# Slot counts for the norm-statistic tiles, and group checking in the seven-product input projection of a two-layer trunk kernel

A Trainium2 kernel in Tile, reviewed for correctness before it was run.

## The reference

~~~python
import jax, jax.numpy as jnp
from jax import lax
import numpy as np
D_MODEL = 1024
BATCH = 1
SEQ = 2048
DEPTH = 2
N_MIXERS = 2
N_LAYERS_A = (DEPTH + 1) // 2
N_LAYERS_B = DEPTH // 2
MIX_WIDTH = D_MODEL
CONV_WIDTH = 3
CONV_GROUPS = 8
POOL_WINDOWS = (2, 4, 8, 16)
N_POOL_GROUPS = len(POOL_WINDOWS)
POOL_GROUP_DIM = MIX_WIDTH // N_POOL_GROUPS
PLE_DIM = 256
EPS = 1e-6
kernel_name = "hybrid_shortconv_pool_ple_trunk"
def rmsnorm(x, g):
    xf = x.astype(jnp.float32)
    r = lax.rsqrt(jnp.mean(xf * xf, axis=-1, keepdims=True) + EPS)
    return (xf * r).astype(x.dtype) * g
def causal_conv3(u, w):
    s = u.shape[1]
    up = jnp.pad(u, ((0, 0), (CONV_WIDTH - 1, 0), (0, 0)))
    return up[:, 0:s] * w[0] + up[:, 1:s + 1] * w[1] + up[:, 2:s + 2] * w[2]
def short_conv_mixer(h, w_in, w_conv, w_out):
    proj = h @ w_in
    b_g, c_g, v, z = jnp.split(proj, 4, axis=-1)
    y = b_g * causal_conv3(c_g * v, w_conv)
    return (jax.nn.silu(z) * y) @ w_out
def causal_window_mean(u, window):
    s = u.shape[1]
    cs = jnp.cumsum(u.astype(jnp.float32), axis=1)
    csp = jnp.pad(cs, ((0, 0), (window, 0), (0, 0)))
    win_sum = csp[:, window:window + s] - csp[:, 0:s]
    count = jnp.minimum(jnp.arange(1, s + 1, dtype=jnp.float32), float(window))
    return (win_sum / count[None, :, None]).astype(u.dtype)
def pool_mixer(h, w_in, w_grp, scale, w_out):
    proj = h @ w_in
    u, z = jnp.split(proj, 2, axis=-1)
    bsz, s, _ = u.shape
    u4 = u.reshape(bsz, s, N_POOL_GROUPS, POOL_GROUP_DIM)
    pooled = jnp.stack([causal_window_mean(u4[:, :, g], w) for g, w in enumerate(POOL_WINDOWS)], axis=2)
    d = pooled - u4
    mixed = jnp.einsum('bsgc,gcd->bsgd', d, w_grp).reshape(bsz, s, MIX_WIDTH) * scale
    return (jax.nn.silu(z) * mixed) @ w_out
def setup_inputs(seed: int = 0) -> dict:
    key = jax.random.key(seed)
    ks = jax.random.split(key, 16)
    f32 = jnp.float32
    E, D, G = MIX_WIDTH, D_MODEL, POOL_GROUP_DIM
    nrm = lambda k, shape, fan_in: jax.random.normal(k, shape, f32) * (fan_in ** -0.5)
    gain = lambda k, shape: 1.0 + 0.02 * jax.random.normal(k, shape, f32)
    return {
        "x": jax.random.normal(ks[0], (BATCH, SEQ, D), f32),
        "p": jax.random.normal(ks[1], (DEPTH, BATCH, SEQ, PLE_DIM), f32),
        "norm_mix": gain(ks[2], (DEPTH, D)),
        "a_w_in": nrm(ks[3], (N_LAYERS_A, D, 4 * E), D),
        "a_w_conv": nrm(ks[4], (N_LAYERS_A, CONV_WIDTH, E), CONV_WIDTH),
        "a_w_out": nrm(ks[5], (N_LAYERS_A, E, D), E),
        "b_w_in": nrm(ks[6], (N_LAYERS_B, D, 2 * E), D),
        "b_w_grp": nrm(ks[7], (N_LAYERS_B, N_POOL_GROUPS, G, G), G),
        "b_scale": gain(ks[8], (N_LAYERS_B, E)),
        "b_w_out": nrm(ks[9], (N_LAYERS_B, E, D), E),
        "ple_norm": gain(ks[10], (DEPTH, D)),
        "ple_w_gate": nrm(ks[11], (DEPTH, D, D), D),
        "ple_w_proj": nrm(ks[12], (DEPTH, PLE_DIM, D), PLE_DIM),
        "final_norm": gain(ks[13], (D,)),
    }
def reference(x, p, norm_mix, a_w_in, a_w_conv, a_w_out, b_w_in, b_w_grp, b_scale, b_w_out,
              ple_norm, ple_w_gate, ple_w_proj, final_norm):
    h = x
    for i in range(DEPTH):
        hn = rmsnorm(h, norm_mix[i])
        j = i // N_MIXERS
        if i % N_MIXERS == 0:
            h = h + short_conv_mixer(hn, a_w_in[j], a_w_conv[j], a_w_out[j])
        else:
            h = h + pool_mixer(hn, b_w_in[j], b_w_grp[j], b_scale[j], b_w_out[j])
        gate = jax.nn.sigmoid(rmsnorm(h, ple_norm[i]) @ ple_w_gate[i])
        h = h + gate * (p[i] @ ple_w_proj[i])
    return rmsnorm(h, final_norm)
_drawn_inputs = setup_inputs
def setup_inputs(seed=0):
    import zlib
    import numpy as np
    out = dict(_drawn_inputs(seed))
    spreads = {}
    factors = {'b_scale': 25.352, 'ple_norm': 29.417, 'final_norm': 7.523}
    for name, (base, spread) in spreads.items():
        noise = np.random.default_rng([zlib.crc32(name.encode()), seed]).standard_normal(out[name].shape)
        drawn = base * np.exp(spread * noise) if base else spread * noise
        out[name] = __import__('jax').numpy.asarray(drawn.astype(out[name].dtype))
    for name, factor in factors.items():
        out[name] = (out[name] * factor).astype(out[name].dtype)
    return out
~~~

## The kernel before

This version deadlocked:

~~~text
DeadlockException: Deadlock detected!
Tile h_7162 (needed by I-7163, InstDMACopy from kernel.py::376) is waiting for a slot of tag 'h' (without tag= or offset=, a tile's tag is its name) of pool 'hp' (bufs=10); all of that tag's slots are held by h_5081, h_5083, h_5085, h_5087, h_5089, h_5091, h_5093, h_5095, h_7152, h_7157.
Tile rb_7040 (needed by I-7041, InstTensorCopy from kernel.py::239) is waiting for a slot of tag 'rb' (without tag= or offset=, a tile's tag is its name) of pool 'st' (bufs=2); all of that tag's slots are held by rb_6720, rb_6855.
Tile mm_7113 (needed by I-7138, InstMatmult from kernel.py::164) is waiting for a slot of tag 'mm' (without tag= or offset=, a tile's tag is its name) of pool 'pm' (bufs=7); all of that tag's slots are held by mm_6955, mm_6956, mm_7012, mm_7013, mm_7067, mm_7068, mm_7112.
Tile w_7251 (needed by I-7252, InstTensorCopy from kernel.py::84) is waiting for a slot of tag 'w' (without tag= or offset=, a tile's tag is its name) of pool 'wring' (bufs=4); all of that tag's slots are held by w_7064, w_7109, w_7199, w_7204.
Tile raw_7554 (needed by I-7555, InstDMACopy from kernel.py::79) is waiting for a slot of tag 'raw' (without tag= or offset=, a tile's tag is its name) of pool 'rawp' (bufs=4); all of that tag's slots are held by raw_7247, raw_7249, s12_7339, s34_7385.
If the tiles on a line above must be live at the same time, raise bufs= for their tag or give some of them another tag.
[cut]
~~~

~~~python
from contextlib import ExitStack
import concourse.bass as bass
import concourse.tile as tile
from concourse import mybir
from concourse._compat import with_exitstack
from concourse.bass_utils import run_bass_kernel_spmd as _run
from concourse.masks import make_identity
F32 = mybir.dt.float32
BF16 = mybir.dt.bfloat16
F32R = mybir.dt.float32r
AF = mybir.ActivationFunctionType
ALU = mybir.AluOpType
P = 128
D = 1024
S = 2048
T = 512
KT = D // P
NCH = S // T
PLE = 256
EPS = 1e-6
WINDOWS = (2, 4, 8, 16)
HALO = 15
G_MIX, G_PLE, G_FIN, C_CONV, C_SCALE, C_INV = 0, 16, 32, 40, 64, 72
NPAR = C_INV + HALO
W_AIN = 0
W_AOUT = 32
W_GATE = (40, 50)
W_BZ = 60
W_BOUT = 68
W_UT = 76
W_GRP = 84
LOOK = 3
NWARM = 10
FOLD_AT = {1: 2, 5: 3}
HK = D // 2
LAG = 3
@with_exitstack
def trunk_kernel(ctx: ExitStack, tc: tile.TileContext, xT, pT, wts, par, out):
    nc = tc.nc
    const = ctx.enter_context(tc.tile_pool(name="const", bufs=1))
    wring = ctx.enter_context(tc.tile_pool(name="wring", bufs=4))
    rawp = ctx.enter_context(tc.tile_pool(name="rawp", bufs=4))
    acts = ctx.enter_context(tc.tile_pool(name="acts", bufs=28))
    hp = ctx.enter_context(tc.tile_pool(name="hp", bufs=10))
    wk = ctx.enter_context(tc.tile_pool(name="wk", bufs=10))
    st = ctx.enter_context(tc.tile_pool(name="st", bufs=2))
    pm = ctx.enter_context(tc.tile_pool(name="pm", bufs=7, space=bass.MemoryType.PSUM))
    pst = ctx.enter_context(tc.tile_pool(name="pst", bufs=1, space=bass.MemoryType.PSUM))
    dram = ctx.enter_context(tc.tile_pool(name="dram", bufs=1, space=bass.MemoryType.DRAM))
    def wtile():
        return wk.tile([P, 528], F32, tag="wk", name="wk")
    par_sb = const.tile([P, NPAR], F32, name="par_sb")
    nc.sync.dma_start(out=par_sb, in_=par)
    def pcol(c):
        return par_sb[:, c:c + 1]
    ident2 = const.tile([P, 2, P], F32, name="ident2")
    for b in range(2):
        make_identity(nc, ident2[:, b, :])
    fold8 = const.tile([P, 8, 64], F32, name="fold8")
    for b in range(8):
        nc.gpsimd.tensor_tensor(out=fold8[:, b, :], in0=ident2[:, 0, 0:64], in1=ident2[:, 1, 64:128], op=ALU.add)
    ones_f = const.tile([P, 1], F32, name="ones_f")
    nc.vector.memset(ones_f, 1.0)
    ones_s = const.tile([P, P], F32, name="ones_s")
    nc.vector.memset(ones_s, 1.0)
    ones_r = const.tile([P, P], F32R, name="ones_r")
    nc.vector.tensor_copy(out=ones_r, in_=ones_s)
    nhalf = const.tile([P, 8], F32, name="nhalf")
    nc.vector.memset(nhalf, -0.5)
    uh = const.tile([P, KT, 2], F32, name="uh")
    nc.vector.memset(uh, 0.0)
    qh = const.tile([P, KT, HALO], F32, name="qh")
    nc.vector.memset(qh, 0.0)
    wcomb = [dram.tile([P, KT, P], F32, name=f"wcomb{j}", tag=f"wcomb{j}") for j in range(KT)]
    y_dram = [dram.tile([P, T], F32, name=f"ydr{j}", tag=f"ydr{j}") for j in range(2 * KT)]
    def load_raw(raw, src, parts=1):
        n = D // parts
        for i in range(parts):
            nc.sync.dma_start(out=raw[:, i * n:(i + 1) * n], in_=src[:, i * n:(i + 1) * n])
    def split_raw(raw, hi, lo, parts=1, eng=nc.vector, n=D):
        n = n // parts
        for i in range(parts):
            c = slice(i * n, (i + 1) * n)
            nc.scalar.copy(out=hi[:, c], in_=raw[:, c])
            eng.tensor_tensor(out=lo[:, c], in0=raw[:, c], in1=hi[:, c].bitcast(F32), op=ALU.subtract)
        return hi, lo
    def wpair(pool, tag):
        w = pool.tile([P, 2, D], F32R, tag=tag, name="w")
        return w[:, 0, :], w[:, 1, :]
    sums = {}
    def load_sums(pair, part):
        if part == 0:
            raw1 = rawp.tile([P, D], F32, tag="raw", name="raw")
            load_raw(raw1, wts[W_AIN + 2 * pair])
            raw2 = rawp.tile([P, D], F32, tag="raw", name="raw")
            load_raw(raw2, wts[W_AIN + 2 * pair + 1])
            sums[pair] = raw1, raw2
            return split_raw(raw1, *wpair(wring, "w"))
        raw1, raw2 = sums[pair][:2]
        if part == 1:
            s12 = rawp.tile([P, D], F32, tag="raw", name="s12")
            nc.vector.tensor_tensor(out=s12[:, :HK], in0=raw2[:, :HK], in1=raw2[:, HK:], op=ALU.add)
            nc.vector.tensor_tensor(out=s12[:, HK:], in0=s12[:, :HK], in1=raw1[:, :HK], op=ALU.subtract)
            sums[pair] = raw1, raw2, s12
            return split_raw(s12, *wpair(wring, "w"))
        if part == 2:
            s34 = rawp.tile([P, D], F32, tag="raw", name="s34")
            nc.vector.tensor_tensor(out=s34[:, :HK], in0=raw1[:, :HK], in1=raw2[:, :HK], op=ALU.subtract)
            nc.vector.tensor_tensor(out=s34[:, HK:], in0=raw1[:, HK:], in1=sums[pair][2][:, HK:], op=ALU.subtract)
            return split_raw(s34, *wpair(wring, "w"))
        hi, lo = wpair(wring, "w")
        split_raw(raw2[:, HK:], hi[:, :HK], lo[:, :HK], n=HK)
        return hi, lo
    def load_granule(key):
        kind, idx = key
        if kind == "sum":
            return load_sums(*idx)
        raw = rawp.tile([P, D], F32, tag="raw", name="raw")
        if kind == "comb":
            load_raw(raw, wcomb[idx].rearrange("p k e -> p (k e)"))
        else:
            load_raw(raw, pT[idx] if kind == "p" else wts[idx])
        if kind in ("p", "pt"):
            hi, lo = (new_act().rearrange("p a t -> p (a t)") for _ in range(2))
        else:
            hi, lo = wpair(wring, "w")
        return split_raw(raw, hi, lo)
    order = []
    def gate_order(layer, ch):
        base = W_GATE[layer]
        r = [("p", layer * NCH + ch)]
        for h in range(2):
            r += [("pt", base + 8 + h)] + [("w", base + 4 * h + o) for o in range(4)]
        return r
    for ch in range(NCH):
        if ch % 2 == 0:
            order += [("sum", (i, part)) for i in range(16) for part in range(4)]
        for i in range(8):
            order.append(("w", W_AOUT + i))
            if ch == 0 and i in FOLD_AT:
                g = FOLD_AT[i]
                order += [("pt", W_GRP + 1)] if g == 2 else []
                order += [("w", W_UT + 2 * g), ("w", W_UT + 2 * g + 1)]
        order += gate_order(0, ch)
        for j in range(KT):
            order += [("comb", j), ("w", W_BZ + j)]
        order += [("w", W_BOUT + i) for i in range(8)]
        order += gate_order(1, ch)
    loaded = []
    pos = [0]
    look = [LOOK]
    def prefetch(upto):
        while len(loaded) < len(order) and len(loaded) <= upto:
            loaded.append(load_granule(order[len(loaded)]))
    def next_granule(key):
        prefetch(pos[0] + look[0])
        assert order[pos[0]] == key, (order[pos[0]], key)
        w = loaded[pos[0]]
        pos[0] += 1
        return w
    def mm(ps, w, col, act, first, last):
        wh, wl = w[0][:, col:col + P], w[1][:, col:col + P]
        ah, al = act
        nc.tensor.matmul(out=ps, lhsT=wh, rhs=ah, start=first, stop=False)
        nc.tensor.matmul(out=ps, lhsT=wh, rhs=al, start=False, stop=False)
        nc.tensor.matmul(out=ps, lhsT=wl, rhs=ah, start=False, stop=last)
    hooks = []
    def nop(*_):
        pass
    def psum():
        return pm.tile([P, T], F32, tag="mm", name="mm")
    def dense_w(w, a, c0=0, c1=T, ps=None):
        ps = psum() if ps is None else ps
        for k in range(KT):
            mm(ps, w, k * P, (a[k][:, 0, c0:c1], a[k][:, 1, c0:c1]), k == 0, k == KT - 1)
        if hooks:
            hooks.pop(0)()
        return ps
    def dense(key, a):
        return dense_w(next_granule(key), a)
    def new_act():
        return acts.tile([P, 2, T], F32R, tag="act", name="act")
    def split_act(y):
        a = new_act()
        nc.scalar.copy(out=a[:, 0, :], in_=y)
        nc.vector.tensor_tensor(out=a[:, 1, :], in0=y, in1=a[:, 0, :].bitcast(F32), op=ALU.subtract)
        return a
    def split_scaled(h, gcol):
        a = new_act()
        nc.scalar.activation(out=a[:, 0, :], in_=h, func=AF.Copy, scale=pcol(gcol))
        nc.vector.scalar_tensor_tensor(out=a[:, 1, :], in0=h, scalar=pcol(gcol), in1=a[:, 0, :].bitcast(F32),
                                       op0=ALU.mult, op1=ALU.subtract)
        return a
    class Stat:
        def __init__(self, n=T):
            self.cols = n
            self.nb = n // P
            self.acc = st.tile([P, T], F32, tag="acc", name="acc")
            self.n = 0
            self.rb = None
        def add(self, h, eng=None, sq_eng=None):
            acc = self.acc[:, :self.cols]
            if self.n == 0:
                nc.scalar.activation(out=acc, in_=h, func=AF.Square)
            else:
                sq = wtile()[:, :self.cols]
                if sq_eng is None:
                    nc.scalar.activation(out=sq, in_=h, func=AF.Square)
                else:
                    sq_eng.tensor_tensor(out=sq, in0=h, in1=h, op=ALU.mult)
                (eng or nc.gpsimd).tensor_tensor(out=acc, in0=acc, in1=sq, op=ALU.add)
            self.n += 1
        def fin1(self):
            hi = st.tile([P, T], F32R, tag="dg", name="acc_hi")
            nc.scalar.copy(out=hi, in_=self.acc)
            lo = st.tile([P, T], F32R, tag="dg", name="acc_lo")
            nc.vector.tensor_tensor(out=lo, in0=self.acc, in1=hi.bitcast(F32), op=ALU.subtract)
            tot = pst.tile([P, 8, 64], F32, tag="st", name="tot")
            for i, part in enumerate((hi, lo)):
                nc.tensor.matmul(out=tot.rearrange("p a b -> p (a b)"), lhsT=ones_r, rhs=part,
                                 start=i == 0, stop=i == 1)
            own = wtile()[:, :T].rearrange("p (a b) -> p a b", b=64)
            nc.vector.tensor_tensor(out=own, in0=tot, in1=fold8, op=ALU.mult)
            ms = st.tile([P, 8], F32, tag="ms8", name="ms8")
            nc.vector.tensor_reduce(out=ms, in_=own, axis=mybir.AxisListType.X, op=ALU.add)
            nc.vector.tensor_scalar(out=ms, in0=ms, scalar1=1.0 / D, scalar2=EPS, op0=ALU.mult, op1=ALU.add)
            r = st.tile([P, 8], F32, tag="r8", name="r8")
            nc.gpsimd.tensor_tensor(out=r, in0=ms, in1=nhalf, op=ALU.pow)
            rs = st.tile([P, 8], F32R, tag="rs", name="rs")
            nc.vector.tensor_copy(out=rs, in_=r)
            nc.vector.tensor_tensor(out=rs[64:, :], in0=r[64:, :], in1=rs[64:, :].bitcast(F32), op=ALU.subtract)
            self.dg = st.tile([P, 8, 64], F32R, tag="dg", name="dg")
            nc.vector.tensor_tensor(out=self.dg, in0=fold8, in1=rs.bitcast(F32).unsqueeze(2).to_broadcast([P, 8, 64]),
                                    op=ALU.mult)
        def fin2(self):
            bc = pst.tile([P, T], F32, tag="st", name="bc")
            nc.tensor.matmul(out=bc, lhsT=ones_r, rhs=self.dg.rearrange("p a b -> p (a b)"), start=True, stop=True)
            self.rb = st.tile([P, T], F32, tag="rb", name="rb")
            nc.scalar.copy(out=self.rb, in_=bc)
        def fin_fast(self):
            nb = self.nb
            tot = pst.tile([P, T], F32, tag="st", name="tot")
            for b in range(nb):
                nc.tensor.matmul(out=tot[:, b:b + 1], lhsT=self.acc[:, b * P:(b + 1) * P], rhs=ones_f,
                                 start=True, stop=True)
            ms = st.tile([P, 4], F32, tag="ms", name="ms")
            nc.vector.tensor_scalar(out=ms[:, :nb], in0=tot[:, 0:nb], scalar1=1.0 / D, scalar2=EPS,
                                    op0=ALU.mult, op1=ALU.add)
            r = st.tile([P, 4], F32, tag="r", name="r")
            nc.gpsimd.tensor_tensor(out=r[:, :nb], in0=ms[:, :nb], in1=nhalf[:, :nb], op=ALU.pow)
            dg = st.tile([P, 4, P], F32, tag="dg", name="dg")
            nc.vector.tensor_tensor(out=dg[:, :nb, :], in0=ident2[:, :nb, :],
                                    in1=r[:, :nb].unsqueeze(2).to_broadcast([P, nb, P]), op=ALU.mult)
            bc = pst.tile([P, T], F32, tag="st", name="bc")
            nc.tensor.matmul(out=bc[:, :self.cols], lhsT=ones_s, rhs=dg[:, :nb, :].rearrange("p a b -> p (a b)"),
                             start=True, stop=True)
            return bc[:, :self.cols]
    def load_x(ch):
        hs = []
        for k in range(KT):
            h = hp.tile([P, T], F32, tag="h", name="h")
            nc.sync.dma_start(out=h, in_=xT[ch, :, k, :])
            hs.append(h)
        return hs
    def norm_tile(h, k, rb, eng):
        hn = wtile()[:, :T]
        eng.tensor_tensor(out=hn, in0=h, in1=rb, op=ALU.mult)
        return split_scaled(hn, G_MIX + k)
    def fold(g, wg, u):
        for half in range(2):
            both = rawp.tile([P, 2, 4, P], F32, tag="raw", name="wc")
            for kk in range(4):
                k = half * 4 + kk
                ps = pm.tile([P, 2, P], F32, tag="mm", name="mm")
                for c in range(2):
                    col = ((g % 2) * 2 + c) * PLE
                    mm(ps.rearrange("p a b -> p (a b)"), u[c], k * P,
                       (wg[0][:, col:col + PLE], wg[1][:, col:col + PLE]), c == 0, c == 1)
                nc.scalar.copy(out=both[:, :, kk, :], in_=ps)
            for i in range(2):
                nc.sync.dma_start(out=wcomb[2 * g + i][:, half * 4:half * 4 + 4, :], in_=both[:, i, :, :])
    def product(ps, w, col, x, first):
        for kk in range(4):
            mm(ps, w, col + kk * P, (x[kk][:, 0, :], x[kk][:, 1, :]), first and kk == 0, kk == 3)
    def copied(ps):
        c = wtile()[:, :T]
        nc.scalar.copy(out=c, in_=ps)
        return c
    def added(ps, c):
        o = wtile()[:, :T]
        nc.vector.tensor_tensor(out=o, in0=ps, in1=c, op=ALU.add)
        return o
    def pair_of(i, X):
        pa, pb = psum(), psum()
        w = next_granule(("sum", (i, 0)))
        product(pa, w, 0, X["x11"], True)
        product(pb, w, HK, X["x21"], True)
        c1 = copied(pa)
        m1 = added(pb, c1)
        w = next_granule(("sum", (i, 1)))
        product(pa, w, HK, X["t2"], False)
        c2 = copied(pa)
        pc = psum()
        product(pc, w, 0, X["t1"], True)
        c5 = copied(pc)
        w = next_granule(("sum", (i, 2)))
        product(pa, w, 0, X["t3"], False)
        n2 = added(pa, c5)
        product(pc, w, HK, X["x22"], False)
        m2 = added(pc, c2)
        w = next_granule(("sum", (i, 3)))
        product(pa, w, 0, X["t4"], False)
        if hooks:
            hooks.pop(0)()
        return m1, m2, pa, n2
    def mixer_a(sc, X):
        ys = []
        for j in range(KT):
            cs1, cs2, v1, v2 = pair_of(2 * j, X)
            us = []
            for t, (c, v) in enumerate(((cs1, v1), (cs2, v2))):
                u = wtile()
                nc.gpsimd.tensor_copy(out=u[:, 0:2], in_=uh[:, j, :] if t == 0 else us[0][:, T:T + 2])
                nc.vector.tensor_tensor(out=u[:, 2:2 + T], in0=v, in1=c, op=ALU.mult)
                us.append(u)
            if sc == 0:
                nc.gpsimd.tensor_copy(out=uh[:, j, :], in_=us[1][:, T:T + 2])
            cvs = []
            for u in us:
                cv = wtile()
                nc.scalar.activation(out=cv[:, :T], in_=u[:, 0:T], func=AF.Copy, scale=pcol(C_CONV + j))
                for t in (1, 2):
                    nc.vector.scalar_tensor_tensor(out=cv[:, :T], in0=u[:, t:t + T],
                                                   scalar=pcol(C_CONV + 8 * t + j),
                                                   in1=cv[:, :T], op0=ALU.mult, op1=ALU.add)
                cvs.append(cv)
            z1, z2, b1, b2 = pair_of(2 * j + 1, X)
            for t, (z, b) in enumerate(((z1, b1), (z2, b2))):
                cv = cvs[t][:, :T]
                zs = wtile()[:, :T]
                nc.scalar.activation(out=zs, in_=z, func=AF.Sigmoid)
                nc.vector.tensor_tensor(out=zs, in0=z, in1=zs, op=ALU.mult)
                nc.vector.tensor_tensor(out=cv, in0=cv, in1=zs, op=ALU.mult)
                if t == 0:
                    y = hp.tile([P, T], F32, tag="h", name="y")
                    nc.vector.tensor_tensor(out=y, in0=b, in1=cv, op=ALU.mult)
                    ys.append(y)
                else:
                    nc.vector.tensor_tensor(out=cv, in0=b, in1=cv, op=ALU.mult)
                    nc.sync.dma_start(out=y_dram[sc * KT + j], in_=cv)
        return ys
    def later_half(sc, j):
        y = wtile()[:, :T]
        nc.sync.dma_start(out=y, in_=y_dram[sc * KT + j])
        return split_act(y)
    NAMES = ("x11", "x21", "t2", "x22", "t1", "t3", "t4")
    def combos(n11, n12, n21, n22):
        yield split_act(n11)
        yield split_act(n21)
        nc.vector.tensor_tensor(out=n12, in0=n22, in1=n12, op=ALU.subtract)
        nc.vector.tensor_tensor(out=n11, in0=n12, in1=n11, op=ALU.add)
        yield split_act(n11)
        yield split_act(n22)
        nc.vector.tensor_tensor(out=n22, in0=n22, in1=n11, op=ALU.subtract)
        yield split_act(n22)
        yield split_act(n12)
        nc.vector.tensor_tensor(out=n21, in0=n21, in1=n11, op=ALU.subtract)
        yield split_act(n21)
    def normed(x, k, rb, eng):
        n = wtile()[:, :T]
        nc.scalar.activation(out=n, in_=x, func=AF.Copy, scale=pcol(G_MIX + k))
        eng.tensor_tensor(out=n, in0=n, in1=rb, op=ALU.mult)
        return n
    def load_one(ch, k):
        h = hp.tile([P, T], F32, tag="h", name="h")
        nc.sync.dma_start(out=h, in_=xT[ch, :, k, :])
        return h
    def build(X, sc, kk, rbs, eng):
        n = [[normed(load_one(2 * sc + t, 2 * kk + r), 2 * kk + r, rbs[t], eng) for t in range(2)] for r in range(2)]
        for name, op in zip(NAMES, combos(n[0][0], n[0][1], n[1][0], n[1][1])):
            X[name].append(op)
    def mixer_b(ch, a, s, extra):
        ys = []
        hooks.extend([s.fin1, nop, s.fin2])
        held = []
        for j in range(KT):
            held.append((j, dense(("comb", j), a), dense(("w", W_BZ + j), a)))
            if s.rb is None:
                continue
            for args in held:
                ys.append(mixer_b_tile(ch, s.rb, *args))
                extra(args[0])
            held = []
        return ys
    def mixer_b_tile(ch, rb, j, q_ps, z_ps):
        w = WINDOWS[j // 2]
        q = wtile()
        nc.gpsimd.tensor_copy(out=q[:, 0:HALO], in_=qh[:, j, :])
        nc.vector.tensor_tensor(out=q[:, HALO:HALO + T], in0=q_ps, in1=rb, op=ALU.mult)
        if ch + 1 < NCH:
            nc.gpsimd.tensor_copy(out=qh[:, j, :], in_=q[:, T:T + HALO])
        end = HALO + T
        cur, step = q, 1
        while step < w:
            lo = HALO - (w - 2 * step)
            nxt = wtile()
            nc.vector.tensor_tensor(out=nxt[:, lo:end], in0=cur[:, lo:end], in1=cur[:, lo - step:end - step],
                                    op=ALU.add)
            cur, step = nxt, 2 * step
        d = wtile()
        lo = 0
        if ch == 0:
            lo = w - 1
            nc.vector.tensor_tensor(out=d[:, 0:lo], in0=cur[:, HALO:HALO + lo], in1=par_sb[:, C_INV:C_INV + lo],
                                    op=ALU.mult)
            nc.vector.tensor_tensor(out=d[:, 0:lo], in0=d[:, 0:lo], in1=q[:, HALO:HALO + lo], op=ALU.subtract)
        nc.vector.scalar_tensor_tensor(out=d[:, lo:T], in0=cur[:, HALO + lo:end], scalar=1.0 / w,
                                       in1=q[:, HALO + lo:end], op0=ALU.mult, op1=ALU.subtract)
        z = wtile()
        nc.vector.tensor_tensor(out=z[:, :T], in0=z_ps, in1=rb, op=ALU.mult)
        sg = wtile()
        nc.scalar.activation(out=sg[:, :T], in_=z[:, :T], func=AF.Sigmoid)
        nc.vector.tensor_tensor(out=z[:, :T], in0=z[:, :T], in1=sg[:, :T], op=ALU.mult)
        nc.vector.scalar_tensor_tensor(out=d[:, :T], in0=d[:, :T], scalar=pcol(C_SCALE + j), in1=z[:, :T],
                                       op0=ALU.mult, op1=ALU.mult)
        return split_act(d[:, :T])
    def mixer_out(base, ys, hs, layer, folds=False):
        s = Stat()
        a = []
        wg = None
        for k in range(KT):
            ps = dense(("w", base + k), ys)
            nc.vector.tensor_tensor(out=hs[k], in0=ps, in1=hs[k], op=ALU.add)
            a.append(split_scaled(hs[k], G_PLE + 8 * layer + k))
            s.add(hs[k], nc.vector if k == KT - 1 else nc.gpsimd)
            if folds and k in FOLD_AT:
                g = FOLD_AT[k]
                wg = next_granule(("pt", W_GRP + 1)) if g == 2 else wg
                fold(g, wg, [next_granule(("w", W_UT + 2 * g + i)) for i in range(2)])
        return a, s
    def gate_mm(w, wp, pt, a, k, c0, c1):
        n = c1 - c0
        if 2 * n <= T:
            both = pm.tile([P, 2, n], F32, tag="mm", name="mm")
            g_ps, p_ps = both[:, 0, :], both[:, 1, :]
        else:
            g_ps, p_ps = psum(), psum()
        dense_w(w, a, c0, c1, g_ps)
        for i in range(2):
            mm(p_ps, wp, ((k % 4) * 2 + i) * P, (pt[0][:, i * T + c0:i * T + c1], pt[1][:, i * T + c0:i * T + c1]),
               i == 0, i == 1)
        return g_ps, p_ps
    def gate_out(g_ps, p_ps, h, rb, c0, c1):
        t = wtile()[:, :c1 - c0]
        nc.vector.tensor_tensor(out=t, in0=g_ps, in1=rb[:, c0:c1], op=ALU.mult)
        nc.scalar.activation(out=t, in_=t, func=AF.Sigmoid)
        nc.vector.tensor_tensor(out=t, in0=p_ps, in1=t, op=ALU.mult)
        nc.vector.tensor_tensor(out=h[:, c0:c1], in0=h[:, c0:c1], in1=t, op=ALU.add)
    def gate(layer, ch, a, hs, s_in, next_gain, extra):
        hooks.extend([s_in.fin1, s_in.fin2])
        s = Stat()
        nxt = []
        pt = next_granule(("p", layer * NCH + ch))
        base = W_GATE[layer]
        held = []
        for k in range(KT):
            if k % 4 == 0:
                wp = next_granule(("pt", base + 8 + k // 4))
            held.append((k,) + gate_mm(next_granule(("w", base + k)), wp, pt, a, k, 0, T))
            if s_in.rb is None:
                continue
            for kk, g_ps, p_ps in held:
                gate_out(g_ps, p_ps, hs[kk], s_in.rb, 0, T)
                if next_gain is not None:
                    nxt.append(split_scaled(hs[kk], next_gain + kk))
                s.add(hs[kk])
                extra(kk)
            held = []
        return nxt, s
    def scale_out(ch, hs, rb, k, c0, c1):
        nc.vector.scalar_tensor_tensor(out=hs[k][:, c0:c1], in0=hs[k][:, c0:c1], scalar=pcol(G_FIN + k), in1=rb,
                                       op0=ALU.mult, op1=ALU.mult)
        nc.sync.dma_start(out=out[ch, :, k, c0:c1], in_=hs[k][:, c0:c1])
    def finals(ch, hs, s):
        def last():
            s.fin2()
            for k in range(KT):
                scale_out(ch, hs, s.rb, k, 0, T)
        return [s.fin1, nop, last]
    def gate_last(layer, ch, a, hs, s_in):
        hooks.extend([s_in.fin1, s_in.fin2])
        pt = next_granule(("p", layer * NCH + ch))
        base = W_GATE[layer]
        half = T // 2
        ss = [Stat(half), Stat(half)]
        held, ws, wps = [], {}, {}
        seq = []
        for i in range(KT + LAG):
            if i < KT:
                seq.append((i, 0))
            if i >= LAG:
                seq.append((i - LAG, 1))
        def finish(hf):
            c0, c1 = hf * half, (hf + 1) * half
            on_pool = (1, 3)
            for k in on_pool:
                nc.scalar.activation(out=hs[k][:, c0:c1], in_=hs[k][:, c0:c1], func=AF.Copy, scale=pcol(G_FIN + k))
            bc = ss[hf].fin_fast()
            rb = st.tile([P, T], F32, tag="rb", name="rb")
            nc.scalar.copy(out=rb[:, :half], in_=bc)
            for q in range(2):
                o = acts.tile([P, 4, half], F32, tag="act", name="o")
                for i in range(4):
                    k = 4 * q + i
                    if k in on_pool:
                        nc.gpsimd.tensor_tensor(out=o[:, i, :], in0=hs[k][:, c0:c1], in1=rb[:, :half], op=ALU.mult)
                    else:
                        nc.vector.scalar_tensor_tensor(out=o[:, i, :], in0=hs[k][:, c0:c1], scalar=pcol(G_FIN + k),
                                                       in1=bc, op0=ALU.mult, op1=ALU.mult)
                if q == 0:
                    nc.sync.dma_start(out=out[ch, :, 0:4, c0:c1], in_=o)
                else:
                    for i in range(0, 4, 2):
                        nc.sync.dma_start(out=out[ch, :, 4 + i:6 + i, c0:c1], in_=o[:, i:i + 2, :])
        for k, hf in seq:
            if hf == 0:
                if k % 4 == 0:
                    wps[k // 4] = next_granule(("pt", base + 8 + k // 4))
                ws[k] = next_granule(("w", base + k))
            c0, c1 = hf * half, (hf + 1) * half
            held.append((k, hf) + gate_mm(ws[k], wps[k // 4], pt, a, k, c0, c1))
            if s_in.rb is None:
                continue
            for kk, h2, g_ps, p_ps in held:
                b0, b1 = h2 * half, (h2 + 1) * half
                gate_out(g_ps, p_ps, hs[kk], s_in.rb, b0, b1)
                ss[h2].add(hs[kk][:, b0:b1], nc.vector)
                if kk == KT - 1:
                    finish(h2)
            held = []
    warm = pst.tile([P, T], F32, tag="st", name="warm")
    wsrc = wk.tile([P, T], BF16, tag="wk", name="wsrc")
    nc.vector.memset(wsrc, 1.0)
    for i in range(NWARM):
        nc.tensor.matmul(out=warm, lhsT=wsrc[:, :P], rhs=wsrc, start=True, stop=True)
    x0 = []
    stats = []
    for t in range(2):
        stats.append(Stat())
        for k in range(KT):
            i = t * KT + k
            if i < 10:
                x = hp.tile([P, T], F32, tag="h", name="x")
            else:
                x = wtile()[:, :T]
            nc.sync.dma_start(out=x, in_=xT[t, :, k, :])
            x0.append(x)
        for k in range(KT):
            stats[t].add(x0[t * KT + k], nc.vector)
    wg = load_granule(("pt", W_GRP))
    us = [load_granule(("w", W_UT + i)) for i in range(2)]
    fold(0, wg, us)
    us = [load_granule(("w", W_UT + 2 + i)) for i in range(2)]
    for t in range(2):
        stats[t].fin1()
        stats[t].fin2()
    fold(1, wg, us)
    X = {name: [] for name in NAMES}
    prefetch(0)
    for t in range(2):
        for k in range(KT):
            x = x0[t * KT + k]
            nc.scalar.activation(out=x, in_=x, func=AF.Copy, scale=pcol(G_MIX + k))
            (nc.vector if t == 0 else nc.gpsimd).tensor_tensor(out=x, in0=x, in1=stats[t].rb, op=ALU.mult)
    gens = [combos(x0[2 * kk], x0[KT + 2 * kk], x0[2 * kk + 1], x0[KT + 2 * kk + 1]) for kk in range(4)]
    for name in NAMES:
        for g in gens:
            X[name].append(next(g))
    for sc in range(2):
        ya = mixer_a(sc, X)
        ys = [split_act(y) for y in ya]
        for t in range(2):
            ch = 2 * sc + t
            more = ch + 1 < NCH
            turn = (sc, t) == (0, 1)
            hs = load_x(ch)
            a, s = mixer_out(W_AOUT, ys, hs, 0, ch == 0)
            a, s = gate(0, ch, a, hs, s, G_MIX + 8, nop)
            nstats = []
            def gather(j):
                if j % 4 == 0:
                    nstats.append(Stat())
                for i in range(2):
                    nstats[-1].add(load_one(2 + j // 4, 2 * (j % 4) + i))
            ys = mixer_b(ch, a, s, gather if turn else nop)
            if turn:
                hooks.extend([nstats[0].fin1, nop, nstats[0].fin2, nstats[1].fin1, nop, nstats[1].fin2])
            a, s = mixer_out(W_BOUT, ys, hs, 1)
            if not more:
                look[0] = 1
                gate_last(1, ch, a, hs, s)
                break
            nys = []
            X = {name: [] for name in NAMES}
            def ahead(k):
                if not turn:
                    nys.append(later_half(sc, k))
                elif k in (3, 5):
                    build(X, 1, (k - 3) // 2, [n.rb for n in nstats], nc.gpsimd)
            _, s = gate(1, ch, a, hs, s, None, ahead)
            hooks.extend(finals(ch, hs, s))
            ys = nys
            if turn:
                for kk in (2, 3):
                    build(X, 1, kk, [n.rb for n in nstats], nc.gpsimd)
def kernel(x, p, norm_mix, a_w_in, a_w_conv, a_w_out, b_w_in, b_w_grp, b_scale, b_w_out,
           ple_norm, ple_w_gate, ple_w_proj, final_norm):
    import numpy as np
    import concourse.bacc as bacc
    (x, p, norm_mix, a_w_in, a_w_conv, a_w_out, b_w_in, b_w_grp, b_scale, b_w_out,
     ple_norm, ple_w_gate, ple_w_proj, final_norm) = (
        np.asarray(t) for t in (x, p, norm_mix, a_w_in, a_w_conv, a_w_out, b_w_in, b_w_grp, b_scale, b_w_out,
                                ple_norm, ple_w_gate, ple_w_proj, final_norm))
    def chunks(t, nk):
        return t.reshape(NCH, T, nk, P).transpose(0, 3, 2, 1)
    def granules(w):
        n = w.shape[1] // P
        return w.reshape(KT, P, n, P).transpose(2, 1, 0, 3).reshape(n, P, D)
    xT = chunks(x[0], KT)
    pT = np.stack([chunks(p[i, 0], 2) for i in range(2)]).reshape(2 * NCH, P, 2 * T)
    evens = [0, 2, 4, 6, 1, 3, 5, 7]
    ain = granules(a_w_in[0]).reshape(4, KT, P, KT, P)[:, :, :, evens].reshape(4, KT, P, D)
    parts = [ain[[1, 2, 3, 0]].transpose(1, 0, 2, 3).reshape(32, P, D), granules(a_w_out[0])]
    for i in range(2):
        proj = ple_w_proj[i].reshape(2, P, 2, 4, P).transpose(2, 1, 3, 0, 4).reshape(2, P, D)
        parts += [granules(ple_w_gate[i]), proj]
    parts += [granules(b_w_in[0][:, D:]), granules(b_w_out[0])]
    parts += [b_w_in[0][:, :D].T.reshape(KT, P, D),
              b_w_grp[0].reshape(2, 2, 2, P, 256).transpose(0, 3, 1, 2, 4).reshape(2, P, D)]
    wts = np.concatenate(parts, axis=0)
    def cols(v):
        return v.reshape(-1, P).T
    inv = np.broadcast_to((1.0 / np.arange(1, HALO + 1)).astype(np.float32), (P, HALO))
    par = np.concatenate([cols(norm_mix), cols(ple_norm), cols(final_norm), cols(a_w_conv[0]), cols(b_scale[0]), inv],
                         axis=1)
    nc = bacc.Bacc("TRN2", target_bir_lowering=False, num_devices=1, dynamic_dma_scratch_size=1024)
    arrays, aps = {}, []
    for name, arr in (("xT", xT), ("pT", pT), ("wts", wts), ("par", par)):
        arr = np.ascontiguousarray(arr)
        arrays[f"in_{name}_dram"] = arr
        aps.append(nc.dram_tensor(f"in_{name}_dram", arr.shape, F32, kind="ExternalInput").ap())
    aps.append(nc.dram_tensor("out_0_dram", (NCH, P, KT, T), F32, kind="ExternalOutput").ap())
    with tile.TileContext(nc, schedule_with_timeline_sim=True) as tc:
        trunk_kernel(tc, *aps)
    r = _run(nc, [arrays], core_ids=[0])
    o = r.results[0]["out_0_dram"]
    return np.ascontiguousarray(o.transpose(0, 3, 2, 1)).reshape(1, S, D)
~~~

## The change

The trunk kernel computes the first mixer's input projection over two token chunks at once with seven block products, and keeps running sums in PSUM across several products. The change moves the `rb` broadcast tiles and the `acc` square sums into pools of three slots each. Two prepared norm factors for the next chunk pair can then live beside the one that the current gate needs. Products that add onto an already closed PSUM sum are marked with `skip_group_check`, because they deliberately reopen it.

~~~diff
--- before.py
+++ after.py
@@ -43,8 +43,10 @@
     acts = ctx.enter_context(tc.tile_pool(name="acts", bufs=28))
     hp = ctx.enter_context(tc.tile_pool(name="hp", bufs=10))
     wk = ctx.enter_context(tc.tile_pool(name="wk", bufs=10))
     st = ctx.enter_context(tc.tile_pool(name="st", bufs=2))
+    rbp = ctx.enter_context(tc.tile_pool(name="rbp", bufs=3))
+    accp = ctx.enter_context(tc.tile_pool(name="accp", bufs=3))
     pm = ctx.enter_context(tc.tile_pool(name="pm", bufs=7, space=bass.MemoryType.PSUM))
     pst = ctx.enter_context(tc.tile_pool(name="pst", bufs=1, space=bass.MemoryType.PSUM))
     dram = ctx.enter_context(tc.tile_pool(name="dram", bufs=1, space=bass.MemoryType.DRAM))
     def wtile():
@@ -157,14 +159,14 @@
         assert order[pos[0]] == key, (order[pos[0]], key)
         w = loaded[pos[0]]
         pos[0] += 1
         return w
-    def mm(ps, w, col, act, first, last):
+    def mm(ps, w, col, act, first, last, skip=False):
         wh, wl = w[0][:, col:col + P], w[1][:, col:col + P]
         ah, al = act
-        nc.tensor.matmul(out=ps, lhsT=wh, rhs=ah, start=first, stop=False)
-        nc.tensor.matmul(out=ps, lhsT=wh, rhs=al, start=False, stop=False)
-        nc.tensor.matmul(out=ps, lhsT=wl, rhs=ah, start=False, stop=last)
+        nc.tensor.matmul(out=ps, lhsT=wh, rhs=ah, start=first, stop=False, skip_group_check=skip)
+        nc.tensor.matmul(out=ps, lhsT=wh, rhs=al, start=False, stop=False, skip_group_check=skip)
+        nc.tensor.matmul(out=ps, lhsT=wl, rhs=ah, start=False, stop=last, skip_group_check=skip)
     hooks = []
     def nop(*_):
         pass
     def psum():
@@ -194,9 +196,9 @@
     class Stat:
         def __init__(self, n=T):
             self.cols = n
             self.nb = n // P
-            self.acc = st.tile([P, T], F32, tag="acc", name="acc")
+            self.acc = accp.tile([P, T], F32, tag="acc", name="acc")
             self.n = 0
             self.rb = None
         def add(self, h, eng=None, sq_eng=None):
             acc = self.acc[:, :self.cols]
@@ -234,9 +236,9 @@
                                     op=ALU.mult)
         def fin2(self):
             bc = pst.tile([P, T], F32, tag="st", name="bc")
             nc.tensor.matmul(out=bc, lhsT=ones_r, rhs=self.dg.rearrange("p a b -> p (a b)"), start=True, stop=True)
-            self.rb = st.tile([P, T], F32, tag="rb", name="rb")
+            self.rb = rbp.tile([P, T], F32, tag="rb", name="rb")
             nc.scalar.copy(out=self.rb, in_=bc)
         def fin_fast(self):
             nb = self.nb
             tot = pst.tile([P, T], F32, tag="st", name="tot")
@@ -280,9 +282,9 @@
             for i in range(2):
                 nc.sync.dma_start(out=wcomb[2 * g + i][:, half * 4:half * 4 + 4, :], in_=both[:, i, :, :])
     def product(ps, w, col, x, first):
         for kk in range(4):
-            mm(ps, w, col + kk * P, (x[kk][:, 0, :], x[kk][:, 1, :]), first and kk == 0, kk == 3)
+            mm(ps, w, col + kk * P, (x[kk][:, 0, :], x[kk][:, 1, :]), first and kk == 0, kk == 3, skip=not first)
     def copied(ps):
         c = wtile()[:, :T]
         nc.scalar.copy(out=c, in_=ps)
         return c
@@ -505,9 +507,9 @@
             on_pool = (1, 3)
             for k in on_pool:
                 nc.scalar.activation(out=hs[k][:, c0:c1], in_=hs[k][:, c0:c1], func=AF.Copy, scale=pcol(G_FIN + k))
             bc = ss[hf].fin_fast()
-            rb = st.tile([P, T], F32, tag="rb", name="rb")
+            rb = rbp.tile([P, T], F32, tag="rb", name="rb")
             nc.scalar.copy(out=rb[:, :half], in_=bc)
             for q in range(2):
                 o = acts.tile([P, 4, half], F32, tag="act", name="o")
                 for i in range(4):
~~~

## The check

The check is the build for the chip, then a run in the instruction-level simulator with its race detector on. The run must end, and the outputs must be finite and agree with the reference within bounds. The ways it can end:

A. it passes
B. a data race: two accesses to the same memory (SBUF, PSUM or DRAM) that nothing orders, a PSUM bank conflict among them
C. a semaphore race: a wait that different increments can meet, or an increment or clear that is not ordered with a wait and can change what the wait sees
D. deadlock or hang: instructions wait on each other for ever, whether the build finds the cycle, the simulator stops, or the run times out
E. NaN or inf turns up in an output or on the way
F. wrong values: finite, but they differ from the reference by more than the check allows
G. a read of memory that was never written or still holds another tile's data, or an access out of bounds
H. the build refuses the kernel: no space, an operand or instruction that the hardware rules do not allow, or a check of the builder such as low-precision accumulation
I. the chip stops the program with an error

## The review, before the run

**Slots of `rb`.** At the turn (sc=0, t=1), `nstats[0].rb` and `nstats[1].rb` stay live until the `build` calls after `gate(1, ...)`. That gate's `s_in.fin2` needs a third. Two slots could not hold this: the gate needs the third before later builds free the first two. With `rbp` at 3 it fits. The next request is `s.fin2` inside `last`, popped by the third `pair_of` of `mixer_a(1)`. By then the gate and all builds precede it, so three slots are free.

**`acc`.** The peak is two: `nstats[0]` with `nstats[1]`, then `nstats[1]` with `mixer_out`'s sum. `gate_last` needs at most three. Safe.

**`dg` (2 slots).** `fin1` uses hi, lo, then dg. Every hook list runs a `fin2` before the next `fin1`, so no dg overlaps another hi/lo pair. Safe.

**`act` (28 slots), the tightest pool.** In the turn's gate, `a` takes 8, `p` 2 and the two `pt` granules 4. The builds at k=3 and k=5 add 14, giving 28 even if the first `pt` were still held. The last two builds add 14 after `a`, `p` and `pt` are done, giving 28 again. `mixer_a(1)` allocates none until `split_act(y)`, which waits only on X's last products. No cycle.

**`h` (10 slots).** In the turn, `hs` holds 8 and the `load_one` tiles rotate through 2. In `mixer_a(1)`, the first y makes 9 before `last` releases `hs`. From chunk 2 to 3, `load_x` stalls on the third tile, but the three dense calls that run `fin1`, `nop`, `last` do not need it. The 0→1 transition already got past the same pattern.

**`w` and `raw`.** In `gate_last`, LAG=3 keeps four w tiles live. The prefetched fifth waits for `(i-3, 1)`, which does not need it. A pair's raw1, raw2, s12 and s34 fill rawp and drain.

**PSUM.** pm 7 + pst 1 = 8 banks. In `pair_of`, `pa` starts with `first=True`; later products use `start=False` in the same bank, with no other group there. The Trainium skill's PSUM page says reads leave the written bits alone and a non-first matmul adds where they are set, so continuing is sound. Copies such as `c2 = copied(pa)` are ordered against the next product by tile tracking. `skip=not first` leaves the opening product checked. In `gate_mm`, g finishes before p starts in the shared bank.

**Algebra.** The s12/s34 halves are A21+A22, S1−A11, A11−A21 and A12−S2. `combos` gives T2, T1, T3 and −T4. Hence m1=C11, m2=P1+P6+P5+P3=C12, pa=U3−P4=C21 and n2=U3+P5=C22. The `evens` order matches x[kk] (even tiles, then odd), and `ain[[1,2,3,0]]` gives c, v, z, b. Correct.

**Unwritten reads.** u uses 514 of 528 columns and q uses 527. Window sums start at 1, 3, 7, 15 for w=16. Half-size `acc` and `rb` are read only in their written half. Safe.

**Races.** `y_dram` and `wcomb` are pool tiles, so stores and reloads are tracked. Output slices are disjoint.

**Numerics.** hi/lo splitting with three products keeps close to fp32; seven-product cancellation costs a small factor.

**Space, the least trusted place.** Per partition in bytes: const 5056, wring 32768, rawp 16384, acts 114688, hp 20480, wk 21120, st 4416, rbp 6144, accp 6144. The total is 227200. The SBUF page gives 229376 active; with the scratch reduced by `dynamic_dma_scratch_size=1024`, 228352 remains, if that figure is per partition. About 1.1 KiB is left. A larger hidden reservation would refuse the build, although the earlier version already used 223104 and was reported only for slots.

A: 0.75, B: 0.03, C: 0.01, D: 0.08, E: 0.01, F: 0.04, G: 0.02, H: 0.05, I: 0.01
Forecast: A.

## The result

The version passed the check. It also gave the right result on a Trainium2 chip.

## Why

**The old deadlock fixes the main point.** Line 239 is the `nc.scalar.copy` in `fin2`, and line 376 is the DMA in `load_one`. The numbers place both in the gate that runs `build`. Tiles mm_7012 and mm_7013 are one gate pair. Twenty-four matmuls follow, 7014 to 7037. Then come `bc` at 7038, its matmul at 7039 and rb_7040, so the waiter is the `fin2` popped in trip k=1.

The two holders, rb_6720 and rb_6855, fit the two `nstats` factors. Their readers, the `build` calls at k=3, at k=5 and after the gate, all come later in the code than the waiter.

Those readers could not run first. `normed` writes a `wk` tile, and tiles of one tag are first written in code order. It therefore queues behind the `t` tile of `gate_out`, whose first write reads the factor still waiting for a slot. The mm, h, w and raw lines are backed up behind this.

`rbp` with `bufs=3` breaks the cycle, because three factors are the peak. The next request is `s.fin2()` inside `last`, popped by the third `pair_of` of `mixer_a(1)`. By then every build and every `gate_out` precedes it in the code. A fourth live factor could close the cycle again (not run); one slot fewer is the run shown.

**`act`, 28 slots.** In that gate, `a` takes 8, the p granule 2 and the two `pt` granules 4. The builds at k=3 and k=5 add 14, which makes 28 if the first `pt` granule, last read at k=3, is still counted. The remaining two builds come after the gate, when `a` has had its last reader. Moving a third build into the gate would ask for up to 35 before `a` is released and could stall it (not run).

**`wk`, 10 slots.** The start holds six x tiles, `wsrc` and one `sq`, which is eight. The second `pair_of` of a trip of `mixer_a` holds the two `cv` tiles, m1, c2, c5 and n2, which is six.

**PSUM sums that are reopened.** `product(pa, w, HK, X["t2"], False)` adds to a bank whose previous product ended with stop set and was then copied out. A `[P, T]` fp32 tile fills one 2 KiB bank, so no other group's start clears its written bits. The Trainium skill's page on PSUM says vector and scalar accesses leave the bits alone and that the last-matmul flag has no observable effect. Adding therefore continues. Passing True instead of False would restart the sum and lose the earlier product, giving finite wrong values (not run).

**Shared bank in `gate_mm`.** `dense_w` finishes the gate half before `mm(p_ps, ...)` starts. Interleaving the two would let the second start clear the first group's bits (not run).

**Space.** By the review's sum the pools take 227200 bytes per partition, and the build accepted them. With the 16 KiB scratch that the SBUF page describes, about 212,800 would remain. `dynamic_dma_scratch_size=1024` therefore matters if it shrinks that reserve per partition (not run).

**Not settled.** Three edits were made together. By count the sums need only two `acc` slots, so `accp` at three looks like spare room; no run separates it. The earlier version stopped in the build, so no run shows what the group check would have said without `skip_group_check`. The deadlock report is cut, so further lines are unknown.

## On a chip

A simulator pass alone leaves open whether the hardware keeps adding in PSUM after a matmul marked as last and a read in between. The PSUM page of the Trainium skill supports that it does, and the one chip run reported gave the right result. Nothing shown covers other timings or repeated runs.

## The review in hindsight

The forecast was right. The deciding step was the count under `rb`: "that gate's `s_in.fin2` needs a third", followed by the check that the next request comes only after the builds. The count of 28 for `act`, as an upper bound, and the PSUM argument also hold.

Two things are thin. The review gives no live count for `wk`, although its first-write order turns the missing `rb` slot into a cycle and the `normed` and `gate_out` tiles pass through it. The count comes to at most eight of ten, so the gap did no harm. The statement "`gate_last` needs at most three" for `acc` is loose: both half sums are first written after `s_in.fin1`, so two are live.

The space figure was named as least trusted with a margin of about 1.1 KiB. The build accepted it, but the true reserve is still not shown.

## What to carry to other kernels

When values are prepared ahead for a later stage, count how many tiles of their tag are live when the current stage asks for its own, and place the last readers in code order. If those readers come after the waiter and write tiles of a tag in which they queue behind tiles first written from the waiter's result, one missing slot can become a cycle. When a PSUM sum is continued after a read, check that no other group's start touches the same bank and quadrants in between. After adding slots, redo the per-partition byte sum.
